# A change to a kernel

A Trainium2 kernel in raw Bass. Each change is traced through the code before it is run; then its result is given, and at the end why.

## The inputs

From the reference program:

~~~python
D_MODEL = 2048
BATCH = 1
SEQ = 256
DEPTH = 1
DEC_BATCH = 8
DEC_SEQ = 4
PAST_LEN = 1024
PAGE_SIZE = 128
A_HEADS = 8
A_DQK = 128
A_DV = 256
A_QK_W = A_HEADS * A_DQK
A_V_W = A_HEADS * A_DV
A_CHUNK = 64
GATE_CAP = 15.0
B_HEADS = 16
B_Q_LORA = 512
B_KV_LORA = 512
B_NOPE = 128
B_ROPE = 64
B_QK = B_NOPE + B_ROPE
B_V = 128
ROPE_THETA = 10000.0
Q_BLOCK = 128
ATTN_SCALE = B_QK ** -0.5
D_FF = 5632
CONV_W = 3
EPS = 1e-6
IN_SPLITS = (A_QK_W, A_QK_W, A_V_W, A_V_W, A_HEADS, A_HEADS, B_Q_LORA, B_KV_LORA, B_ROPE, D_MODEL, D_MODEL)
D_IN = sum(IN_SPLITS)
kernel_name = 'hybrid_mlstm_mla_convffn_step'
~~~

The reference program's inputs, by name, type and shape:

~~~text
x_prompt: float32 [1, 256, 2048]
x_sample: float32 [8, 4, 2048]
cache_kv_latent: float32 [1, 80, 128, 512]
cache_k_rope: float32 [1, 80, 128, 64]
state_mlstm_C: float32 [1, 8, 8, 128, 256]
state_mlstm_n: float32 [1, 8, 8, 128]
state_mlstm_m: float32 [1, 8, 8]
state_conv: float32 [1, 8, 2, 11264]
page_table: int32 [8, 8]
g_attn_norm: float32 [1, 2048]
w_in: float32 [1, 2048, 11344]
b_gates: float32 [1, 16]
g_q_a: float32 [1, 512]
w_uq: float32 [1, 512, 16, 192]
g_qk_nope_q: float32 [1, 128]
g_qk_rope_q: float32 [1, 32]
g_kv_a: float32 [1, 512]
w_uk: float32 [1, 512, 16, 128]
w_uv: float32 [1, 512, 16, 128]
g_qk_nope_k: float32 [1, 128]
g_qk_rope_k: float32 [1, 32]
g_mlstm_out: float32 [1, 2048]
w_branch_a: float32 [1, 2048, 2048]
w_branch_b: float32 [1, 2048, 2048]
w_out: float32 [1, 2048, 2048]
g_ffn_norm: float32 [1, 2048]
w_up: float32 [1, 2048, 11264]
w_conv: float32 [1, 3, 11264]
b_conv: float32 [1, 11264]
w_down: float32 [1, 5632, 2048]
~~~

## The kernel

This version passes the check below. Parts that the changes do not touch are left out, as marked.

~~~python
from contextlib import ExitStack
import numpy as np
import concourse.bass as bass
from concourse import mybir
F32 = mybir.dt.float32
F32R = mybir.dt.float32r
I32 = mybir.dt.int32
ALU = mybir.AluOpType
ACT = mybir.ActivationFunctionType
AX = mybir.AxisListType
P = 128
D = 2048
KC = D // P
S_P, NB, S_S = 256, 8, 4
# ... lines 15 to 18 left out
NPG = PAST // PAGE
NPOOL = 80
AH, DQK, DV = 8, 128, 256
BH, QL, KVL, NOPE, ROPE, BV = 16, 512, 512, 128, 64, 128
LC = KVL // P
# ... lines 24 to 42 left out
    def of(self, mul=1, add=0):
        if self.i is None:
            return self.c * mul + add
        return self.i * (self.step * mul) + (self.c * mul + add)
    def div(self, n, add=0, mul=1):
# ... lines 48 to 50 left out
    def mod(self, n):
        return self.c % n
def need(eng, sem, value):
    if isinstance(value, int) and value < 1:
        return
    eng.wait_ge(sem, value)
class Own:
    def __init__(self, sem):
        self.sem, self.count = sem, At(0)
    def step(self, eng, ins):
        ins.then_inc(self.sem, 1)
        self.count = self.count + 1
        eng.wait_ge(self.sem, self.count.of())
# ... lines 64 to 69 left out
def constants():
# ... lines 71 to 97 left out
    put("of_b", (r[:, None] // S_S == b[None, :]) * 1.0)
    put("first_of_b", (r[:, None] == S_S * b[None, :]) * 1.0)
    put("cols_of_b", np.broadcast_to((r[None, None, :] // S_S == b[None, :, None]) * 1.0, (P, NB, N_S)))
    put("pick", np.broadcast_to(np.eye(AH)[:, :, None], (AH, AH, P)))
    st = np.arange(S_S)
    put("new_seen", np.where((r[:, None, None] // S_S == b[None, :, None])
                             & (r[:, None, None] % S_S <= st[None, None, :]), 0, NEG))
# ... lines 105 to 108 left out
    pos[:N_S, 2] = PAST + np.arange(N_S) % S_S
# ... lines 110 to 114 left out
def build(nc, A, O):
    ctx = ExitStack()
    def sb(stack, name, shape, dt=F32):
        return stack.enter_context(nc.sbuf_tensor(name, shape, dt))
    def lasting(name):
        return ctx.enter_context(nc.semaphore(name))
    phase_sems = []
    def sem(name):
        phase_sems.append(nc.alloc_semaphore(name=name))
        return phase_sems[-1]
# ... lines 125 to 134 left out
    with ctx:
        bank = [ctx.enter_context(nc.psum_tensor(f"bank{i}", [P, 512], F32)) for i in range(8)]
# ... lines 137 to 150 left out
        def store(eng, dst, src, add=1):
            n_stored[0] += add
# ... lines 153 to 167 left out
        def w_load(sp, n, view, col, width=P, k0=0, kc=KC):
            need(sp, w_lo, n.of(1, -3))
            slot = stage[:, n.mod(4), :].rearrange("p (k m) -> p k m", m=P)
            src = view[:, k0:k0 + kc, bass.ds(col, width)]
            sp.dma_start(slot[:, 0:kc, 0:width], src).then_inc(w_landed[n.mod(4)], 16)
        def split_hi(act, n, width=P, kc=KC):
# ... lines 174 to 176 left out
            h = ws["hi"][:, n.mod(2), :].rearrange("p (k m) -> p k m", m=P)[:, 0:kc, 0:width]
            act.activation(h, a, ACT.Copy).then_inc(w_hi, 1)
        def split_lo(dve, n, width=P, kc=KC):
            need(dve, w_hi, n.of(1, 1))
            a = stage[:, n.mod(4), :].rearrange("p (k m) -> p k m", m=P)[:, 0:kc, 0:width]
            h = ws["hi"][:, n.mod(2), :].rearrange("p (k m) -> p k m", m=P)[:, 0:kc, 0:width]
            lo = ws["lo"][:, n.mod(2), :].rearrange("p (k m) -> p k m", m=P)[:, 0:kc, 0:width]
            dve.tensor_tensor(lo, a, h.bitcast(F32), ALU.subtract).then_inc(w_lo, 1)
        def block(pe, n, z, xH, xL, width=P, kc=KC, first=True, last=True):
# ... lines 186 to 189 left out
            for k in range(kc):
                hi = ws["hi"][:, n.mod(2), k * P:k * P + width]
                lo = ws["lo"][:, n.mod(2), k * P:k * P + width]
                pe.matmul(out, hi, xH(k), start=first and k == 0, stop=False)
                pe.matmul(out, hi, xL(k), start=False, stop=False)
                mm = pe.matmul(out, lo, xH(k), start=False, stop=last and k == kc - 1)
# ... lines 196 to 198 left out
        with ExitStack() as ph:
            rows = sb(ph, "gain_rows", [60, P])
            rows_zero, rows_in, rows_t = sem("rows_zero"), sem("rows_in"), sem("rows_t")
# ... lines 202 to 212 left out
                @blk.vector
                def _(dve):
                    dve.memset(rows[:], 0.0).then_inc(rows_zero, 1)
                    dve.wait_ge(rows_t, 1)
                    dve.tensor_copy(vec[:], bank[0][:, 0:60])
                @blk.tensor
                def _(pe):
                    pe.wait_ge(cst_in, 16)
                    pe.wait_ge(rows_in, 16 * 11)
                    pe.transpose(bank[0][:, 0:60], rows[:], ident[0:60, 0:60]).then_inc(rows_t, 1)
        kept = ctx.enter_context(ExitStack())
# ... lines 224 to 231 stand in the diff
        cnL = sb(kept, "cnL", [P, LC, P], F32R)
        lat_v = A["cache_kv_latent"][0]
        kr_v = A["cache_k_rope"][0]
        heads = kept.enter_context(ExitStack())
        ckvT = sb(heads, "ckvT", [P, LC, T])
        cqT = sb(heads, "cqT", [P, LC, T])
        zkr = sb(heads, "zkr", [ROPE + 2 * AH, T])
        page_in, uk_in = sem("page_in"), sem("uk_in")
        nm = {x: lasting("nm_" + x) for x in ("sq", "sum", "rt", "r", "y", "hi", "lo")}
        nm_calls = [0]
        def norm_parts(ph, tag):
            return dict(sq=sb(ph, "sq" + tag, [P, 2, T]), r=sb(ph, "r" + tag, [P, T]), y=sb(ph, "y" + tag, [P, 2, T]))
        class Norm:
            def __init__(self, buf, src, nch, gain, psum, H, L):
# ... lines 246 to 249 left out
                self.buf, self.src, self.n, self.gain, self.ps, self.H, self.L = buf, src, nch, gain, psum, H, L
            def add(self, pe, c):
                pe.wait_ge(nm["sq"], self.c0 + c + 1)
                pe.matmul(self.ps[:, 0:T], ones, self.buf["sq"][:, c % 2, :], start=c == 0,
                          stop=c == self.n - 1).then_inc(nm["sum"], 1)
            def tensor(self, pe):
                for c in range(self.n):
                    self.add(pe, c)
            def scalar(self, act, ready=lambda c: None):
# ... lines 259 to 265 left out
                act.activation(self.buf["r"][:], self.ps[:, 0:T], ACT.Sqrt, scale=1.0 / (self.n * P), bias=eps).then_inc(nm["rt"], 1)
                if self.H is not None:
                    for c in range(self.n):
                        act.wait_ge(nm["y"], self.c0 + c + 1)
                        act.activation(self.H[:, c, :], self.buf["y"][:, c % 2, :], ACT.Copy).then_inc(nm["hi"], 1)
            def vector(self, dve):
                dve.wait_ge(nm["rt"], self.k0 + 1)
                dve.reciprocal(self.buf["r"][:], self.buf["r"][:]).then_inc(nm["r"], 1)
                dve.wait_ge(nm["r"], self.k0 + 1)
                for c in range(self.n):
                    if self.H is not None:
                        if c >= 2:
                            dve.wait_ge(nm["lo"], self.lo0() + c - 1)
# ... lines 279 to 281 left out
                    dve.scalar_tensor_tensor(dst, self.src[:, c, :], vec[:, self.gain + c:self.gain + c + 1], self.buf["r"][:],
                                             ALU.mult, ALU.mult).then_inc(nm["y"], 1)
                    if self.H is not None and c >= 1:
                        self.low(dve, c - 1)
                if self.H is not None:
# ... lines 287 to 289 left out
            def low(self, dve, c):
                dve.wait_ge(nm["hi"], self.h0 + c + 1)
                dve.tensor_tensor(self.L[:, c, :], self.buf["y"][:, c % 2, :], self.H[:, c, :].bitcast(F32), ALU.subtract).then_inc(nm["lo"], 1)
        Norm.calls = 0
        splits = [0]
        def norm(buf, src, nch, gain, psum, H=None, L=None):
            x = Norm(buf, src, nch, gain, psum, H, L)
            x.h0 = splits[0]
            if H is not None:
# ... lines 299 to 308 left out
        gates_in = sem("gates_in")
        x_in, x_t, x_copied, x_ready = sem("x_in"), sem("x_t"), sem("x_copied"), sem("x_ready")
        W0 = ROPE + 2 * AH
        with ExitStack() as ph:
            xnH = sb(ph, "xnH_a", [P, KC, T], F32R)
            xnL = sb(ph, "xnL_a", [P, KC, T], F32R)
            ws["hi"] = sb(ph, "w_hi_a", [P, 2, KC * P], F32R)
            ws["lo"] = sb(ph, "w_lo_a", [P, 2, KC * P], F32R)
# ... lines 317 to 322 left out
            with nc.Block() as blk:
                @blk.sync
                def _(sp):
# ... lines 326 to 332 left out
                    sp.wait_ge(nm["lo"], KC)
# ... lines 334 to 337 left out
                def _(pe):
                    pe.wait_ge(x_in, 32)
                    for c in range(KC):
# ... lines 341 to 345 left out
                        if c >= 1:
                            nx.add(pe, c - 1)
                    nx.add(pe, KC - 1)
                    pe.wait_ge(nm["lo"], KC)
# ... lines 350 to 392 left out
        with ExitStack() as ph:
# ... lines 394 to 400 left out
            uq_in = [sem("uq_in0"), sem("uq_in1")]
            (q_mm, q_ev, q_m4, q_dif, q_rot, q_sq, q_ss, q_rt, q_rc, q_nrm, q_t, q_tev, q_zero) = (
                sem("q_" + x) for x in ("mm", "ev", "m4", "dif", "rot", "sq", "ss", "rt", "rc", "nrm", "t", "tev", "zero"))
            c_t, c_ev, c_rot = sem("c_t"), sem("c_ev"), sem("c_rot")
# ... lines 405 to 412 left out
            with nc.Block() as blk:
                @blk.sync
                def _(sp):
                    def load(g):
                        need(sp, q_mm, g.of(1, -1))
                        sp.dma_start(uq[:, g.mod(2)], uq_v[:, :, bass.ds(g.of() * GW, GW)]).then_inc(uq_in[g.mod(2)], 16)
# ... lines 419 to 517 left out
                def _(dve):
                    dve.memset(krg[:], 0.0).then_inc(q_zero, 1)
                    dve.memset(q_tok[:], 0.0).then_inc(q_zero, 1)
                    dve.scalar_tensor_tensor(gq[:, 0:1], vec[:, G_NQ:G_NQ + 1], SCALE, vec[:, G_NK:G_NK + 1], ALU.mult, ALU.mult).then_inc(q_zero, 1)
                    dve.scalar_tensor_tensor(gq[:, 1:2], vec[:, G_RQ:G_RQ + 1], SCALE, vec[:, G_RK:G_RK + 1], ALU.mult, ALU.mult).then_inc(q_zero, 1)
                    dve.wait_ge(c_ev, 2)
                    k1, k2 = krg[:, :, 0:h2], krg[:, :, h2:ROPE]
                    for j, (x, w) in enumerate(((k1, cos), (k2, sin), (k2, cos), (k1, sin))):
                        dve.tensor_tensor(rot[:, j, :, 0, :], x, w, ALU.mult).then_inc(c_rot, 1)
                    dve.wait_ge(c_rot, 4)
                    dve.tensor_tensor(krr[:, :, 0:h2], rot[:, 0, :, 0, :], rot[:, 1, :, 0, :], ALU.subtract).then_inc(q_dif, 1)
                    dve.tensor_tensor(krr[:, :, h2:], rot[:, 2, :, 0, :], rot[:, 3, :, 0, :], ALU.add).then_inc(q_dif, 1)
                    dve.wait_ge(q_dif, 2)
                    cb, sb_ = (x.unsqueeze(2).broadcast_to([P, 3, 2, h2]) for x in (cos, sin))
                    def rotate(g):
# ... lines 533 to 535 left out
                        for j, (x, w) in enumerate(((x1, cb), (x2, sb_), (x2, cb), (x1, sb_))):
                            dve.tensor_tensor(rot[:, j], x, w, ALU.mult).then_inc(q_m4, 1)
                        dve.wait_ge(q_m4, g.of(4, 4))
                        dve.tensor_tensor(x1, rot[:, 0], rot[:, 1], ALU.subtract).then_inc(q_rot, 1)
                        dve.tensor_tensor(x2, rot[:, 2], rot[:, 3], ALU.add).then_inc(q_rot, 1)
                    def scale(g):
                        dve.wait_ge(q_sq, g.of(1, 1))
                        dve.tensor_reduce(rq[:, g.mod(2), :].rearrange("p (t a) -> p t a", a=2), sqq[:], AX.X, ALU.add).then_inc(q_ss, 1)
# ... lines 544 to 547 left out
                        dve.tensor_tensor(q, q, rq[:, g.mod(2), :].unsqueeze(2).broadcast_to([P, 6, BQK]), ALU.mult).then_inc(q_nrm, 1)
# ... lines 549 to 555 left out
        with ExitStack() as ph:
# ... lines 557 to 563 left out
            (k_mm, k_ev, k_sq, k_ss, k_ad, k_rt, k_rc, k_sc, k_sr, k_t, k_tev, k_r2, k_s2) = (
                sem("k_" + x) for x in ("mm", "ev", "sq", "ss", "ad", "rt", "rc", "sc", "sr", "t", "tev", "r2", "s2"))
            u_t, u_ev, u_q, u_qev, u_qhi, u_cn = (sem("u_" + x) for x in ("t", "ev", "q", "qev", "qhi", "cn"))
            UNITS = [(t, g) for t in range(3) for g in range(4)]
            NTU = 8
            with nc.Block() as blk:
# ... lines 570 to 655 left out
                def _(dve):
# ... lines 657 to 665 left out
                    def absorbed(h):
                        dve.wait_ge(u_q, h + 1)
                        q_ = bank[6 + h % 2][:, 0:LC * N_S].rearrange("p (k b s) -> p k b s", k=LC, b=NB)
                        dve.tensor_copy(qlatH[:, :, :, h, :], q_).then_inc(u_qhi, 1)
                        dve.wait_ge(u_qhi, h + 1)
                        dve.tensor_tensor(qlatL[:, :, :, h, :], q_, qlatH[:, :, :, h, :].bitcast(F32), ALU.subtract).then_inc(u_qev, 1)
                    for u, (t, g) in enumerate(UNITS):
# ... lines 673 to 675 left out
                        dve.tensor_reduce(rkp[0:n, u % 2, :], sqk[0:n, u % 2, :].rearrange("p (a d) -> p a d", a=4), AX.X, ALU.add).then_inc(k_ss, 1)
                        dve.wait_ge(k_ss, u + 1)
                        dve.tensor_scalar(rkp[0:n, u % 2, :], rkp[0:n, u % 2, :], ssr2[0:n, t:t + 1], None, ALU.add).then_inc(k_ad, 1)
# ... lines 679 to 681 left out
                        else:
# ... lines 683 to 685 left out
                            dve.tensor_tensor(kk, kk, rkp[:, u % 2, :].unsqueeze(2).broadcast_to([P, 4, NOPE]), ALU.mult).then_inc(k_sc, 1)
                            need(dve, k_t, 2 * (u - 1))
                            dve.tensor_tensor(krh[:, u % 2], krr[:, t, :].unsqueeze(1).broadcast_to([P, 4, ROPE]),
                                              rkp[:, u % 2, :].unsqueeze(2).broadcast_to([P, 4, ROPE]), ALU.mult).then_inc(k_sr, 1)
# ... lines 690 to 692 left out
        with ExitStack() as ph:
# ... lines 694 to 701 left out
            uv_in = sem("uv_in")
            (e_q, e_v, e_vev, e_s, e_sm, e_mx, e_ex, e_rc, e_nm, e_t, e_tev, e_o, e_oev) = (
                sem("e_" + x) for x in ("q", "v", "vev", "s", "sm", "mx", "ex", "rc", "nm", "t", "tev", "o", "oev"))
            e_st = [sem("e_st0"), sem("e_st1")]
            PARTS = ((0, 128), (128, 384))
            seen = C("seen")
            with nc.Block() as blk:
                @blk.sync
                def _(sp):
                    for k in range(LC):
                        sp.dma_start(stage[:, k, :], A["w_uv"][0, k * P:(k + 1) * P].rearrange("c h d -> c (h d)")).then_inc(uv_in, 16)
                    def out(h):
                        sp.wait_ge(e_oev, h.of(1, 1))
                        sp.dma_start(hb_dram[:, bass.ds(h.of(), 1), 0:S_P].rearrange("p o t -> p (o t)"), ho[:, h.mod(2), :]).then_inc(e_st[h.mod(2)], 16)
# ... lines 716 to 721 left out
                def _(pe):
                    def scores(h):
# ... lines 724 to 732 left out
                        for t, (c0, c1) in enumerate(PARTS):
                            keys = slice(0, c1 - c0)
                            pe.matmul(bank[2 + a][:, c0:c1], qh[:, a, t * P:(t + 1) * P],
                                      KT[:, bass.ds(h.of(), 1), keys].rearrange("p o s -> p (o s)"), start=True, stop=False)
                            mm = pe.matmul(bank[2 + a][:, c0:c1], qrh[:, a, t * P:(t + 1) * P],
                                           krT[:, bass.ds(h.of(), 1), keys].rearrange("p o s -> p (o s)"), start=False, stop=True)
# ... lines 739 to 794 left out
                def _(dve):
                    def place(h):
                        a = h.mod(2)
                        need(dve, e_s, h.of(1, -1))
                        dve.tensor_copy(qh[:, a, :], qT[:, bass.ds(h.of(), 1), 0:S_P].rearrange("p o t -> p (o t)")).then_inc(e_q, 1)
                        dve.tensor_copy(qrh[:, a, :], qrT[:, bass.ds(h.of(), 1), 0:S_P].rearrange("p o t -> p (o t)")).then_inc(e_q, 1)
                    def soft(h):
# ... lines 802 to 804 left out
                        dve.tensor_tensor(sm[:, a, :], bank[2 + a][:, 0:3 * P], seen, ALU.add).then_inc(e_sm, 1)
                        dve.wait_ge(e_sm, h.of(1, 1))
                        for t, (c0, c1) in enumerate(PARTS):
                            dve.tensor_reduce(mx[:, a, t:t + 1], sm[:, a, c0:c1], AX.X, ALU.max, negate=True).then_inc(e_mx, 1)
                    def norm_(h):
# ... lines 810 to 813 left out
                        for t, (c0, c1) in enumerate(PARTS):
                            dve.tensor_scalar(sm[:, a, c0:c1], sm[:, a, c0:c1], sums[:, a, t:t + 1], None, ALU.mult).then_inc(e_nm, 1)
# ... lines 816 to 830 left out
        with ExitStack() as ph:
            NJ = NPG + 1
            HQ = BH * S_S
# ... lines 834 to 844 left out
            rk = sb(ph, "rk", [P, 2, NPG, BH])
            sc = sb(ph, "sc_s", [P, 2, NJ, HQ])
            scn = sb(ph, "scn", [N_S, NB, BH, S_S])
            mxp = sb(ph, "mxp", [P, 2, P])
            mxc = sb(ph, "mxc", [HQ, 2])
            mxw = sb(ph, "mxw", [HQ, 2, P])
            psums = sb(ph, "psums", [P, 2, HQ])
            rs = sb(ph, "rs", [HQ, 2])
            ol = sb(ph, "ol", [P, KVL])
            olat = sb(ph, "olat", [P, LC, BH, N_S])
            hs = sb(ph, "hs", [P, BH, N_S])
            krrT = sb(ph, "krrT", [ROPE, P])
            f_in = [[sem(f"f_in{b}_{j}") for j in range(2)] for b in range(2)]
# ... lines 858 to 866 stand in the diff
            def batches(body):
                body(At(0), False, False)
                body(At(1), True, False)
                def middle(i):
                    body(At(0, 2, i), True, False)
                    body(At(1, 2, i), True, False)
                def end():
                    body(At(NB - 2), True, False)
                    body(At(NB - 1), True, True)
                return middle, end
            with nc.Block() as blk:
                @blk.sync
                def _(sp):
                    def load(b, j):
                        v = sp.value_load(page[0:1, bass.ds(b.of(NPG, j), 1)], min_val=0, max_val=NPOOL - 1)
                        dst = latf[:, b.mod(2), j]
                        need(sp, f_o, b.of(NJ, j + 1 - 2 * NJ))
                        sp.dma_start(dst[:, 0:KVL], lat_v[bass.ds(v, 1)].rearrange("o p c -> (o p) c")).then_inc(f_in[b.mod(2)][j // HALF], 16)
                        sp.dma_start(dst[:, KVL:], kr_v[bass.ds(v, 1)].rearrange("o p c -> (o p) c")).then_inc(f_in[b.mod(2)][j // HALF], 16)
# ... lines 886 to 905 left out
                def _(pe):
                    def turn(b, j):
                        if j % HALF == 0:
                            pe.wait_ge(f_in[b.mod(2)][j // HALF], b.div(2, 1, 32 * HALF))
                        need(pe, f_lo, b.of(NPG, j))
                        need(pe, f_rt, b.of(NPG, j))
                        for k in range(LC):
                            pe.transpose(bank[4][:, k * P:(k + 1) * P], latf[:, b.mod(2), j, k * P:(k + 1) * P], ident)
                        pe.transpose(bank[7][0:ROPE, 0:P], latf[:, b.mod(2), j, KVL:], ident).then_inc(f_t, 1)
                    def keys(b, j):
                        a = j % 2
                        pe.wait_ge(f_lo, b.of(NPG, j + 1))
                        for g in range(4):
                            if b.i is None and b.c == 0 and j == 0:
                                pe.wait_ge(uk_lo, g + 1)
                            need(pe, n_sq, b.of(4 * NPG, 4 * j + g - 3))
                            cols = slice(g * GC, (g + 1) * GC)
                            for k in range(LC):
                                h, lo = latH[:, a, k * P:(k + 1) * P], latL[:, a, k * P:(k + 1) * P]
                                pe.matmul(bank[g][:], h, ukH[:, k, cols], start=k == 0, stop=False)
                                pe.matmul(bank[g][:], h, ukL[:, k, cols], start=False, stop=False)
                                mm = pe.matmul(bank[g][:], lo, ukH[:, k, cols], start=False, stop=k == LC - 1)
                            mm.then_inc(n_k, 1)
# ... lines 929 to 952 stand in the diff
                        pe.matmul(ps, krrT[:], qrS[:].rearrange("p h (b s) -> p b h s", b=NB), start=False, stop=True).then_inc(f_sn, 1)
                    def maxima(b):
                        pe.wait_ge(f_mxp, b.of(1, 1))
                        need(pe, f_oev, b.of(1))
                        pe.transpose(bank[6][:, 0:P], mxp[:, b.mod(2), :], ident).then_inc(f_mt, 1)
                    def spread(b):
                        pe.wait_ge(f_mw, b.of(1, 1))
                        pe.matmul(bank[6][:, P:P + HQ], mxw[:, b.mod(2), :], ident[0:HQ, 0:HQ], start=True, stop=True).then_inc(f_mb, 1)
                    def denominators(b):
                        pe.wait_ge(f_ps, b.of(1, 1))
                        pe.matmul(bank[6][0:HQ, 0:1], psums[:, b.mod(2), :], ones[:, 0:1], start=True, stop=True).then_inc(f_sum, 1)
                    def values(b, j0, j1):
# ... lines 965 to 967 left out
                        for j in range(j0, j1):
                            n = P if j < NPG else N_S
                            lat_ = latf[:, a, j, 0:KVL] if j < NPG else c_new[:]
                            pe.matmul(bank[6][0:HQ, :], sc[0:n, a, j, :], lat_, start=j == 0, stop=j == NJ - 1).then_inc(f_o, 1)
# ... lines 972 to 976 left out
                    def batch(b, post, last):
                        for j in range(NPG):
# ... lines 979 to 992 left out
                            if post and j == 5:
                                values(b - 1, 5, NJ)
                            if post and j == 6:
                                turn_out(b - 1)
                    pe.transpose(bank[6][0:ROPE, 0:N_S], krr[0:N_S, 2, :], ident[0:N_S, 0:N_S]).then_inc(f_kt, 1)
                    turn(At(0), 0)
                    pe.wait_ge(f_neg, 1)
# ... lines 1000 to 1007 left out
                    values(At(NB - 1), 0, NJ)
# ... lines 1009 to 1017 left out
                def _(act):
                    def hi(b, j):
                        act.wait_ge(f_t, b.of(NPG, j + 1))
                        need(act, f_s, b.of(NPG, j - 1))
                        act.activation(sqr[:, j % 2, :], latf[:, b.mod(2), j, KVL:], ACT.Square, accum_out=ssr[:, b.mod(2), j:j + 1])
                        act.activation(latH[:, j % 2, :], bank[4][:], ACT.Copy).then_inc(f_hi, 1)
                        act.activation(rT[:, j % 2, :], bank[7][0:ROPE, 0:P], ACT.Copy).then_inc(f_rt, 1)
# ... lines 1025 to 1029 left out
                    def root(b):
                        act.wait_ge(f_ra, b.of(1, 1))
                        act.activation(rk[:, b.mod(2)], rk[:, b.mod(2)], ACT.Sqrt, scale=1.0 / BQK, bias=eps).then_inc(f_rr, 1)
                    def exps(b):
                        a = b.mod(2)
                        act.wait_ge(f_sub, b.of(2, 2))
                        act.activation(sc[:, a, 0:NPG, :], sc[:, a, 0:NPG, :], ACT.Exp).then_inc(f_ex, 1)
                        act.activation(sc[0:N_S, a, NPG, :], sc[0:N_S, a, NPG, :], ACT.Exp).then_inc(f_ex, 1)
                    def batch(b, post, last):
                        for j in range(NPG):
                            if j + 1 < NPG:
                                hi(b, j + 1)
                            elif not last:
                                hi(b + 1, 0)
# ... lines 1044 to 1047 left out
                    act.wait_ge(f_kt, 1)
                    act.wait_ge(f_zero, 3)
                    act.activation(krrT[:, 0:N_S], bank[6][0:ROPE, 0:N_S], ACT.Copy).then_inc(f_neg, 1)
                    hi(At(0), 0)
# ... lines 1052 to 1061 left out
                        act.activation(hs[:, h, :], bank[h % 2][:, 0:N_S], ACT.Copy).then_inc(f_hev, 1)
                @blk.vector
                def _(dve):
                    dve.memset(krrT[:], 0.0).then_inc(f_zero, 1)
                    dve.memset(mxp[:], 0.0).then_inc(f_zero, 1)
                    dve.memset(ol[:], 0.0).then_inc(f_zero, 1)
                    dve.wait_ge(f_zero, 3)
                    def lo(b, j):
                        dve.wait_ge(f_hi, b.of(NPG, j + 1))
                        dve.tensor_tensor(latL[:, j % 2, :], bank[4][:], latH[:, j % 2, :].bitcast(F32), ALU.subtract).then_inc(f_lo, 1)
                    def sums(b, j):
                        for g in range(4):
# ... lines 1074 to 1091 stand in the diff
                        dve.wait_ge(f_m8, b.of(1, 1))
                        dve.wait_ge(f_snc, b.of(1, 1))
                        dve.tensor_tensor(mxp[0:N_S, a, 0:HQ], mxp[0:N_S, a, 0:HQ], sc[0:N_S, a, NPG, :], ALU.max).then_inc(f_mxp, 1)
                    def maxima(b):
                        a = b.mod(2)
                        dve.wait_ge(f_mt, b.of(1, 1))
                        dve.tensor_reduce(mxc[:, a:a + 1], bank[6][0:HQ, 0:P], AX.X, ALU.max).then_inc(f_mc, 1)
                        dve.wait_ge(f_mc, b.of(1, 1))
                        dve.tensor_copy(mxw[:, a, :], mxc[:, a:a + 1].broadcast_to([HQ, P])).then_inc(f_mw, 1)
                    def less(b):
                        a = b.mod(2)
                        dve.wait_ge(f_mb, b.of(1, 1))
                        mb = bank[6][:, P:P + HQ]
                        dve.tensor_tensor(sc[:, a, 0:NPG, :], sc[:, a, 0:NPG, :], mb.unsqueeze(1).broadcast_to([P, NPG, HQ]), ALU.subtract).then_inc(f_sub, 1)
                        dve.tensor_tensor(sc[0:N_S, a, NPG, :], sc[0:N_S, a, NPG, :], mb[0:N_S], ALU.subtract).then_inc(f_sub, 1)
                    def total(b):
                        a = b.mod(2)
                        dve.wait_ge(f_ex, b.of(2, 2))
                        dve.tensor_reduce(psums[:, a, :], sc[:, a, 0:NPG, :].rearrange("p j q -> p q j"), AX.X, ALU.add).then_inc(f_p8, 1)
                        dve.wait_ge(f_p8, b.of(1, 1))
                        dve.tensor_tensor(psums[0:N_S, a, :], psums[0:N_S, a, :], sc[0:N_S, a, NPG, :], ALU.add).then_inc(f_ps, 1)
                    def inverse(b):
                        dve.wait_ge(f_sum, b.of(1, 1))
                        dve.reciprocal(rs[:, b.mod(2):b.mod(2) + 1], bank[6][0:HQ, 0:1]).then_inc(f_rs, 1)
                    def out(b):
                        a = b.mod(2)
                        dve.wait_ge(f_o, b.of(NJ, NJ))
                        dve.wait_ge(f_rs, b.of(1, 1))
                        need(dve, f_ot, b.of(1))
                        dve.tensor_scalar(ol[0:HQ, :], bank[6][0:HQ, :], rs[:, a:a + 1], None, ALU.mult).then_inc(f_ol, 1)
                    def out_turned(b):
                        dve.wait_ge(f_ot, b.of(1, 1))
                        for k in range(LC):
                            ins = dve.tensor_copy(olat[:, k, :, bass.ds(b.of(S_S), S_S)],
                                                  bank[6][:, k * P:k * P + HQ].rearrange("p (h s) -> p h s", s=S_S))
                        ins.then_inc(f_oev, 1)
                    def batch(b, post, last):
                        for j in range(NPG):
                            if j + 1 < NPG:
                                lo(b, j + 1)
# ... lines 1132 to 1137 stand in the diff
                                less(b - 1)
                            if post and j == 2:
                                total(b - 1)
                            if post and j == 3:
                                inverse(b - 1)
                            if post and j == 5:
                                out(b - 1)
                            if post and j == 6:
                                out_turned(b - 1)
                        scale(b)
                    lo(At(0), 0)
# ... lines 1149 to 1152 left out
                    dve.wait_ge(f_sn, 1)
                    dve.tensor_tensor(scn[:], bank[5][0:N_S, :].rearrange("p (b h s) -> p b h s", b=NB, h=BH),
                                      rk_new[0:N_S].unsqueeze(1).unsqueeze(3).broadcast_to([N_S, NB, BH, S_S]), ALU.mult).then_inc(f_sn1, 1)
                    dve.wait_ge(f_sn1, 1)
                    dve.tensor_tensor(scn[:], scn[:], new_seen.unsqueeze(2).broadcast_to([N_S, NB, BH, S_S]), ALU.add).then_inc(f_scn, 1)
# ... lines 1158 to 1167 left out
        kept.close()
# ... lines 1169 to 1180 left out
        ws["hi"] = sb(ctx, "w_hi_b", [P, 2, KC * P], F32R)
        ws["lo"] = sb(ctx, "w_lo_b", [P, 2, KC * P], F32R)
# ... lines 1183 to 1191 left out
        with ExitStack() as ph:
# ... lines 1193 to 1206 left out
            g_in, g_pe, g_act, g_cp, g_a, g_row, g_red = (sem("g_" + x) for x in ("in", "pe", "act", "cp", "a", "row", "red"))
            vo = dve_own
            with nc.Block() as blk:
                @blk.sync
                def _(sp):
                    sp.dma_start(gb[:], A["b_gates"].broadcast_to([P, 2 * AH])).then_inc(g_in, 16)
                    for s in range(S_S):
                        sp.dma_start(m0s[s:N_S:S_S, :], A["state_mlstm_m"][0]).then_inc(g_in, 16)
# ... lines 1215 to 1221 left out
                    store(sp, O["mlstm_m_s"][0], m_out[0:N_S:S_S, 1, :])
# ... lines 1223 to 1267 left out
                def _(dve):
# ... lines 1269 to 1275 left out
                    dve.tensor_tensor(g3[:], gate_tok[:], gb[:].unsqueeze(1).broadcast_to([P, 3, 2 * AH]), ALU.add).then_inc(g_cp, 1)
# ... lines 1277 to 1281 left out
                    dve.tensor_tensor(ga[:], li[:], nb_[:, 0:3, :], ALU.add).then_inc(g_a, 1)
# ... lines 1283 to 1286 left out
                    for h in range(AH):
# ... lines 1288 to 1293 left out
                        dve.tensor_reduce(Me[:, 0, h:h + 1], row[:, 0:S_P], AX.X, ALU.max).then_inc(g_red, 1)
# ... lines 1295 to 1314 left out
                    dve.tensor_tensor(decm[:], dif[0:N_S, 7, :].unsqueeze(1).broadcast_to([N_S, NB, AH]),
                                      C("first_of_b").unsqueeze(2).broadcast_to([N_S, NB, AH]), ALU.mult).then_inc(g_a, 1)
                    dve.wait_ge(g_pe, 5)
                    dve.tensor_copy(decb[:].rearrange("p b h -> p (b h)"), bank[1][:, 0:NB * AH])
        with ExitStack() as ph:
# ... lines 1320 to 1341 left out
            H = {x: sem("h_" + x) for x in names}
            c_in = [sem("c_in0"), sem("c_in1")]
            c_out = [sem("c_out0"), sem("c_out1")]
            cp_out = [sem("cp_out0"), sem("cp_out1")]
# ... lines 1346 to 1359 left out
            with nc.Block() as blk:
                @blk.sync
                def _(sp):
                    def heads_(h, n, blocks, chain):
# ... lines 1364 to 1367 left out
                        sp.dma_start(Cs[:, a, :, 0:DV], A["state_mlstm_C"][0][:, bass.ds(h.of(), 1)].rearrange("b o d v -> d (b o) v")).then_inc(c_in[a], 16)
# ... lines 1369 to 1381 left out
                def _(pe):
                    def step(h, j):
# ... lines 1384 to 1406 left out
                        if j == 2:
                            pe.wait_ge(H["vc1"], h.of(2, 2))
                            pe.wait_ge(H["sc"], h.of(2, 2))
# ... lines 1410 to 1448 left out
                def _(act):
# ... lines 1450 to 1470 left out
                    def step(h, j):
                        a = h.mod(2)
                        if j == 0:
# ... lines 1474 to 1477 left out
                            act.activation(nmr[:], neg_MT[:], ACT.Copy, scale=ident[0:AH, bass.ds(h.of(), 1)]).then_inc(H["nmr"], 1)
# ... lines 1479 to 1484 left out
                        if j == 2:
                            act.wait_ge(H["num"], h.of(1, 1))
                            need(act, H["dn"], h.of(7))
                            act.activation(dws[:], bank[5][0:N_S, 0:DVE_], ACT.Copy, scale=gws[:, bass.ds(h.of(), 1)]).then_inc(H["ds"], 1)
# ... lines 1489 to 1494 left out
                            act.activation(ssm[:], ssm[:], ACT.Sqrt, scale=1.0 / DV, bias=eps).then_inc(H["rt"], 1)
                        if j == 3:
                            for c in range(2):
                                act.wait_ge(H["y"], h.of(2, c + 1))
                                act.activation(haH[:, bass.ds(h.of(2, c), 1), :].rearrange("p o t -> p (o t)"), yh[:, c, :], ACT.Copy).then_inc(H["H"], 1)
# ... lines 1500 to 1503 left out
                            act.dma_start(O["mlstm_C_p"][0, 0, bass.ds(h.of(), 1)].rearrange("o d v -> (o d) v"), Cp[:, a, 0:DV]).then_inc(cp_out[a], 16)
                            act.activation(n_all[:, bass.ds(h.of(), 1)], Cp[:, a, DV:], ACT.Copy).then_inc(H["nall"], 1)
                        if j == 5:
                            act.wait_ge(H["csu"], h.of(NB, NB))
                            act.dma_start(O["mlstm_C_s"][0][:, bass.ds(h.of(), 1)].rearrange("b o d v -> d (b o) v"), Cs[:, a, :, 0:DV]).then_inc(c_out[a], 16)
# ... lines 1509 to 1521 left out
                def _(pool):
                    def step(h, j):
                        if j == 0:
# ... lines 1525 to 1527 left out
                            pool.tensor_tensor(qm[:], qT_[:, a, S_P:].unsqueeze(1).broadcast_to([P, NB, N_S]),
                                               C("cols_of_b").rearrange("p (b s) -> p b s", b=NB), ALU.mult).then_inc(H["qm"], 1)
                            pool.wait_ge(H["kw"], h.of(3, 3))
                            need(pool, H["cs"], h.of(NB))
                            pool.tensor_tensor(km[:], kw[0:N_S, 2, :].unsqueeze(1).broadcast_to([N_S, NB, DQK]),
                                               C("of_b").unsqueeze(2).broadcast_to([N_S, NB, DQK]), ALU.mult).then_inc(H["km"], 1)
# ... lines 1534 to 1538 left out
                def _(dve):
                    def step(h, j):
                        a = h.mod(2)
                        col = bass.ds(h.of(), 1)
                        if j == 0:
# ... lines 1544 to 1546 left out
                            for t, (q0, n) in enumerate(TILES):
                                dve.tensor_scalar(kw[0:n, t, :], bank[4][0:n, t * P:(t + 1) * P], gwk[0:n, t, col], None, ALU.mult).then_inc(H["kw"], 1)
                            dve.wait_ge(c_in[a], h.div(2, 1, 16))
                            dve.tensor_copy(Cs[:, a, :, DV:].rearrange("p b o -> p (b o)"), nT[:, :, col].rearrange("p b o -> p (b o)")).then_inc(H["nc"], 1)
                        if j == 1:
                            dve.wait_ge(H["nm"], h.of(1, 1))
                            nm_ = bank[6]
                            dve.scalar_tensor_tensor(W[:, 0:S_P], nm_[:, 0:S_P], ga[:, 0, col], seen_t, ALU.add, ALU.min).then_inc(H["w"], 1)
                            dve.scalar_tensor_tensor(W[:, S_P:3 * P], nm_[:, P:S_P], ga[:, 1, col], seen_t[:, 0:P], ALU.add, ALU.min).then_inc(H["w"], 1)
                            dve.scalar_tensor_tensor(W[0:N_S, 3 * P:], nm_[0:N_S, S_P:T], ga[0:N_S, 2, col], seen_t_s, ALU.add, ALU.min).then_inc(H["w"], 1)
                            dve.wait_ge(H["ex"], h.of(2, 2))
                            dve.tensor_tensor(sc_[:, 0:3 * P], bank[5][:, 0:3 * P], W[:, 0:3 * P], ALU.mult).then_inc(H["sc"], 1)
                            dve.tensor_tensor(sc_[0:N_S, 3 * P:], bank[5][0:N_S, 3 * P:3 * P + N_S], W[0:N_S, 3 * P:], ALU.mult).then_inc(H["sc"], 1)
                        if j == 2:
                            dve.wait_ge(H["ds"], h.of(1, 1))
                            dve.tensor_tensor(ns[:], bank[7][0:N_S, 0:DVE_], dws[:], ALU.add).then_inc(H["dn"], 1)
# ... lines 1563 to 1702 left out
        def attention_parts(ph):
            def hi(act):
# ... lines 1705 to 1707 left out
            def lo(dve):
# ... lines 1709 to 2051 left out
~~~

## The check

Each version is built for the chip and then run in the instruction-level simulator with its race detector on. The run must end, and the outputs must be finite and agree with the reference within bounds. A version can fail by a data race, a semaphore race, a deadlock, NaN or inf, wrong values, a read of memory that it has not written, or a refusal by the build. The simulator fills memory that was never written with NaN and refuses most reads of bytes that still belong to an earlier tile. The race detector takes semaphore waits and drains, with what follows from them, as order. Queue order serves between TensorE's matmuls and transposes, except in the row-tile case below; on another engine it does not order a compute instruction's write after an earlier compute instruction's read, whatever the distance. It also counts as data races, when nothing orders them, two engines on one PSUM bank and 32-partition quadrant, reads included; two matmuls from different row tiles of one tiling mode into one bank and quadrant; and two Pool instructions in which different Q7 cores both read or both write the same 16 partitions, the cores being counted from each operand's start partition. A wait on an engine's compute instruction covers its earlier compute instructions. Most reads of SBUF or PSUM bytes last written under another tensor's name are refused, padding included.

## Change 1, to the kernel above

~~~diff
--- before.py
+++ after.py
@@ -224,8 +224,8 @@
         page = sb(kept, "page", [1, NB * NPG], I32)
         c_new = sb(kept, "c_new", [N_S, KVL])
         qrS = sb(kept, "qrS", [ROPE, BH, N_S])
-        qlatH = sb(kept, "qlatH", [P, LC, NB, BH, S_S], F32R)
-        qlatL = sb(kept, "qlatL", [P, LC, NB, BH, S_S], F32R)
+        qlat = sb(kept, "qlat", [P, LC, NB, 2, BH, S_S], F32R)
+        qlatH, qlatL = qlat[:, :, :, 0], qlat[:, :, :, 1]
         krr = sb(kept, "krr", [P, 3, ROPE])
         rk_new = sb(kept, "rk_new", [P, BH])
         cnH = sb(kept, "cnH", [P, LC, P], F32R)
@@ -858,9 +858,9 @@
             uk_land = [sem(f"uk_land{g}") for g in range(4)]
             uk_hi, uk_lo = sem("uk_hi"), sem("uk_lo")
             n_k, n_sq, n_red = (sem("n_" + x) for x in ("k", "sq", "red"))
-            (f_kt, f_neg, f_zero, f_sn, f_sn1, f_scn, f_t, f_hi, f_rt, f_lo, f_s, f_ra, f_rr, f_rc, f_sev, f_snc, f_m8, f_mxp,
+            (f_kt, f_fold, f_neg, f_zero, f_sn, f_sn1, f_scn, f_t, f_hi, f_rt, f_lo, f_s, f_ra, f_rr, f_rc, f_sev, f_snc, f_m8, f_mxp,
              f_mt, f_mc, f_mw, f_mb, f_sub, f_ex, f_p8, f_ps, f_sum, f_o, f_rs, f_ol, f_ot, f_oev, f_h, f_hev) = (
-                sem("f_" + x) for x in ("kt", "neg", "zero", "sn", "sn1", "scn", "t", "hi", "rt", "lo", "s", "ra", "rr", "rc", "sev", "snc",
+                sem("f_" + x) for x in ("kt", "fold", "neg", "zero", "sn", "sn1", "scn", "t", "hi", "rt", "lo", "s", "ra", "rr", "rc", "sev", "snc",
                                         "m8", "mxp", "mt", "mc", "mw", "mb", "sub", "ex", "p8", "ps", "sum", "o", "rs", "ol", "ot", "oev", "h", "hev"))
             new_seen = C("new_seen").rearrange("p (b s) -> p b s", b=NB)
             uk_v = A["w_uk"][0].rearrange("(k p) h d -> p k (h d)", p=P)
@@ -929,24 +929,21 @@
                     def scores(b, j):
                         a = j % 2
                         pe.wait_ge(f_rt, b.of(NPG, j + 1))
-                        if j == 0:
-                            if b.i is None and b.c == 0:
-                                pe.wait_ge(f_scn, 1)
-                            need(pe, f_sev, b.of(1))
-                        ps = bank[5][:, j * HQ:(j + 1) * HQ]
+                        if b.i is None and b.c == 0 and j == 0:
+                            pe.wait_ge(f_scn, 1)
+                        need(pe, f_fold, b.of(NPG, j - 3))
+                        both = bank[5][:, j % 4 * 2 * HQ:(j % 4 + 1) * 2 * HQ]
+                        ps = both[:, 0:HQ]
                         for k in range(LC):
                             h, lo = latH[:, a, k * P:(k + 1) * P], latL[:, a, k * P:(k + 1) * P]
-                            qh_ = qlatH[:, k, bass.ds(b.of(), 1)].rearrange("p o h s -> p (o h s)")
-                            ql_ = qlatL[:, k, bass.ds(b.of(), 1)].rearrange("p o h s -> p (o h s)")
-                            pe.matmul(ps, h, qh_, start=k == 0, stop=False)
-                            pe.matmul(ps, h, ql_, start=False, stop=False)
-                            pe.matmul(ps, lo, qh_, start=False, stop=False)
+                            pe.matmul(both, h, qlat[:, k, bass.ds(b.of(), 1)].rearrange("p o t h s -> p (o t h s)"), start=k == 0, stop=False)
+                            pe.matmul(ps, lo, qlat[:, k, bass.ds(b.of(), 1), 0].rearrange("p o h s -> p (o h s)"), start=False, stop=False)
                         pe.matmul(ps, rT[:, a, :], qrS[:, :, bass.ds(b.of(S_S), S_S)], start=False, stop=True).then_inc(f_s, 1)
                     def new_scores():
                         ps = bank[5][:]
                         for k in range(LC):
-                            qh_ = qlatH[:, k].rearrange("p b h s -> p (b h s)")
-                            ql_ = qlatL[:, k].rearrange("p b h s -> p (b h s)")
+                            qh_ = qlatH[:, k].rearrange("p b h s -> p b (h s)")
+                            ql_ = qlatL[:, k].rearrange("p b h s -> p b (h s)")
                             pe.matmul(ps, cnH[:, k, :], qh_, start=k == 0, stop=False)
                             pe.matmul(ps, cnH[:, k, :], ql_, start=False, stop=False)
                             pe.matmul(ps, cnL[:, k, :], qh_, start=False, stop=False)
@@ -1074,18 +1071,23 @@
                             dve.wait_ge(n_sq, b.of(4 * NPG, 4 * j + g + 1))
                             dve.tensor_reduce(rk[:, b.mod(2), j, g * 4:g * 4 + 4], sq[:, g % 2, :].rearrange("p (h d) -> p h d", d=NOPE), AX.X,
                                               ALU.add).then_inc(n_red, 1)
+                    def fold(b, j):
+                        if j == 0:
+                            need(dve, f_o, b.of(NJ, -NJ))
+                        dve.wait_ge(f_s, b.of(NPG, j + 1))
+                        both = bank[5][:, j % 4 * 2 * HQ:(j % 4 + 1) * 2 * HQ].rearrange("p (t q) -> p q t", t=2)
+                        dve.tensor_reduce(sc[:, b.mod(2), j, :], both, AX.X, ALU.add).then_inc(f_fold, 1)
                     def scale(b):
                         a = b.mod(2)
+                        fold(b, NPG - 1)
                         dve.wait_ge(n_red, b.of(4 * NPG, 4 * NPG))
                         dve.tensor_tensor(rk[:, a], rk[:, a], ssr[:, a, :].unsqueeze(2).broadcast_to([P, NPG, BH]), ALU.add).then_inc(f_ra, 1)
                         dve.wait_ge(f_rr, b.of(1, 1))
                         dve.reciprocal(rk[:, a], rk[:, a]).then_inc(f_rc, 1)
                         dve.wait_ge(f_rc, b.of(1, 1))
-                        need(dve, f_o, b.of(NJ, -NJ))
-                        dve.wait_ge(f_s, b.of(NPG, NPG))
-                        dve.tensor_tensor(sc[:, a, 0:NPG, :].rearrange("p j (h s) -> p (j h) s", s=S_S),
-                                          bank[5][:].rearrange("p (x s) -> p x s", s=S_S),
-                                          rk[:, a].rearrange("p j h -> p (j h)").unsqueeze(2).broadcast_to([P, NPG * BH, S_S]), ALU.mult).then_inc(f_sev, 1)
+                        dve.wait_ge(f_fold, b.of(NPG, NPG))
+                        x_ = sc[:, a, 0:NPG, :].rearrange("p j (h s) -> p (j h) s", s=S_S)
+                        dve.tensor_tensor(x_, x_, rk[:, a].rearrange("p j h -> p (j h)").unsqueeze(2).broadcast_to([P, NPG * BH, S_S]), ALU.mult).then_inc(f_sev, 1)
                         dve.tensor_copy(sc[0:N_S, a, NPG, :], scn[:, bass.ds(b.of(), 1)].rearrange("p o h s -> p (o h s)")).then_inc(f_snc, 1)
                         dve.wait_ge(f_sev, b.of(1, 1))
                         dve.tensor_reduce(mxp[:, a, 0:HQ], sc[:, a, 0:NPG, :].rearrange("p j q -> p q j"), AX.X, ALU.max).then_inc(f_m8, 1)
@@ -1132,6 +1134,8 @@
                             elif not last:
                                 lo(b + 1, 0)
                             sums(b, j)
+                            if j >= 1:
+                                fold(b, j - 1)
                             if post and j == 0:
                                 maxima(b - 1)
                             if post and j == 1:
~~~

### Trace

**Step 1. The hunks, in order.**
- Kept buffers: `qlatH` and `qlatL`, each `[P, LC, NB, BH, S_S]` F32R, become one tensor `qlat` `[P, LC, NB, 2, BH, S_S]` with two views.
- Semaphores: `f_fold` is added to both name lists, second in each.
- `scores`: bank 5 becomes a ring of four slots of 2·HQ = 128 columns. The per-batch wait on `f_sev` goes, and a per-page wait on `f_fold` comes. Three matmuls per k become two.
- `new_scores`: the moving views become `p b (h s)`.
- DVE: a new `fold(b, j)` reduces a bank 5 slot into `sc[:, a, j, :]`. `scale` calls `fold(b, NPG - 1)`, drops its own `f_o` and `f_s` waits, waits on `f_fold`, and multiplies `sc` in place.
- DVE `batch`: `fold(b, j - 1)` runs after `sums(b, j)` for j ≥ 1.

**Step 2. The merged tensor.** Each old tensor holds 4·8·16·4 = 2048 elements, 8192 bytes per partition. The new one holds 4096 elements, 16384 bytes, so the space is unchanged. `absorbed` writes `qlatH[:, :, :, h, :]`, now with steps 1024 (k), 128 (b) and 1 (s), and likewise the low half. Both halves go through views of `qlat`, so every byte that `scores` reads under `qlat` was written under that name. In `"p o t h s -> p (o t h s)"` the steps are t 64, h 4, s 1, which merge into 128 contiguous columns. In `new_scores` b now steps 128 while h and s merge to 64, which matches the rearrangement chosen. The neighbouring `krrT` matmul already passes a multi-dimensional moving operand to the same flat `ps`.

**Step 3. The arithmetic of a slot.** For j = 0, `both` is columns 0:128 and `ps` is 0:64. The first matmul, `start=k == 0`, puts hi·qH in 0:64 and hi·qL in 64:128. The lo·qH and rope products add only to 0:64. `fold` views the slot as `"p (t q) -> p q t"` and adds over t, giving hi·qH + lo·qH + rope + hi·qL, the old sum. The Trainium skill says `first_mm` clears the bits of the whole 2 KiB bank and not its data, so slots already finished keep their values. No other group is open in bank 5 during a page, since PE issues one page's matmuls together. Values hold. The upper 64 columns receive no `stop=True`; the skill says `last_mm` has no observable effect on hardware.

**Step 4. Waits for slot reuse and deadlock.** `need(pe, f_fold, b.of(NPG, j - 3))`: for b = 0, pages 0 to 3 ask for at most 0 and skip; page 4 asks for 1, the fold of page 0 in the same slot. Page 7 asks for 4. For b = 1, page 0 asks for 5, the fold of page 4. So each slot is folded before it is overwritten. DVE reaches `fold(0, 0)` in its iteration 1, well before PE needs it for page 4. No cycle appears in these lines.

**Step 5. The `sc` slots.** `fold` at j = 0 keeps `need(dve, f_o, b.of(NJ, -NJ))`: b = 2 asks for 9, all of batch 0's value matmuls, which read the same `sc` half. The in-place multiply waits for `f_fold` at 8b + 8, so the DVE read follows every DVE write. `f_sev` still orders the maximum. These close.

**Step 6. Who is in bank 5 at once?** The ring separates columns, but all 512 columns lie in one bank, and both PE and DVE touch all four quadrants. The Trainium skill's PSUM page states that TensorE writing and VectorE reading one bank and quadrant collide even at disjoint columns. The old code let DVE read bank 5 only in `scale`, after `f_s` reached 8b + 8, and let PE return only after `need(pe, f_sev, b.of(1))`. That exclusion is removed. Is there another chain that keeps `fold(b, j-1)` apart from a later page's `scores`?

`fold(0, j-1)` waits for `f_s` ≥ j, which ends page j-1 only. `scores(0, j)` waits for `f_rt` and for `f_fold` ≥ j-3, the fold of page j-4. Neither names the other. With j = 2: DVE reads slot 1, columns 128:256, after `f_s` ≥ 2; PE may write slot 2, columns 256:384, with `f_fold` asking for -1, which is skipped.

**Step 7. Could the other waits supply the order?** PE's `batch` body, the order of `turn`, `keys` and `scores`, is partly left out, so the possible orders are tested.

DVE runs `lo(b, j+1)`, `sums(b, j)`, `fold(b, j-1)`, then `lo(b, j+2)`. `sums(b, j)` waits for `n_sq` ≥ 4j+4, which presumably follows `keys(b, j)`; the ACT squaring lines are left out.

- `keys(j)` before `scores(j)`: `sums(j)` can finish as soon as `keys(j)` is squared, while PE proceeds to `scores(j)`. `fold(j-1)` then meets it.
- `scores(j)` before `keys(j)`: `scores(j)` is covered by the wait on `n_sq`. The next, `scores(j+1)`, needs `f_rt` ≥ j+2, from `hi(j+1)`. That `hi` asks for `f_t` and `f_s`, not for the fold. `keys(j+1)` asks for `f_lo` ≥ j+2, posted by `lo(j+1)`, which precedes `fold(j-1)` on DVE. So `scores(j+1)` is unordered with it.
- `scores` one page behind: `scores(j)` after `keys(j+1)`. That `keys` asks for `n_sq` up to 4j+4 only, so again nothing reaches past `fold(j-1)`.

The first printed PE wait that does imply `fold(j-1)` is `f_lo` ≥ j+3, in `keys(j+2)` or `turn(j+3)`. With one `keys` and one `scores` per page, a `scores` falls before it in each order.

**Step 8. The remaining places.** At a batch's end `fold(b, 7)` runs inside `scale(b)`, while `scores(b+1, 0)` asks only for `f_fold` ≥ 8b+5: the same overlap. `new_scores` is read into `scn` before `f_scn`, on which the first `scores` still waits, so that pair is ordered.

**Step 9. Weighing.** Layout, values, reuse of slots and the `sc` hand-off hold. The bank is shared without order between PE writes and DVE reads, from the first batch on. It is a missing order, not dependent on timing for a detector that follows semaphores. The left-out PE body could save it only with an extra wait not visible here. The forecast is a PSUM bank conflict in bank 5, between `fold` and a later page's `scores`.

Verdict before the run: it fails with a data race (chance of passing: 4 in 100).

### Result

The version failed with a data race.

~~~text
PsumBankConflict: PSUM bank conflict (core 0): DVE READ(bank5) and the earlier PE WRITE(bank5) both use PSUM bank 5, partitions 0-31, and nothing orders them: the earlier instruction is PE instruction #1366 and engine DVE is only synchronized with PE instructions through #1358.
Prior Instruction I-3681 :  PE Matmult out=[dt.float32@bank5_set+128:[[512, 128], [1, 64]]] in=[dt.float32r@qlat_set+3072:[[4096, 128], [1, 64]], dt.float32r@latL_set+896:[[1024, 128], [1, 128]]] start_tensor_calc=False stop_tensor_calc=False tile_size=(128, 128) tile_position=(0, 0) 
Current Instruction I-8522 : DVE TensorReduce wait:S[f_s]>=1 out=[dt.float32@sc_s_set:[[1152, 128], [1, 64]]] in=[dt.float32@bank5_set:[[512, 128], [1, 64], [64, 2]]] op=AluOpType.add axis=AxisListType.X  update:S[f_fold]++1
~~~

## Trying a fix

Step 6 found this fault: the DVE read is `fold(0, 0)`, counted by `f_s` ≥ 1, and PE #1366 is the last `lo` matmul of `scores(0, 1)`, beyond #1358. `scores` must wait for the preceding page's fold, because bank 5, not a slot, is the unit.

~~~diff
--- before.py
+++ after.py
@@ -932,5 +932,5 @@
                         if b.i is None and b.c == 0 and j == 0:
                             pe.wait_ge(f_scn, 1)
-                        need(pe, f_fold, b.of(NPG, j - 3))
+                        need(pe, f_fold, b.of(NPG, j))
                         both = bank[5][:, j % 4 * 2 * HQ:(j % 4 + 1) * 2 * HQ]
                         ps = both[:, 0:HQ]
~~~

`scores(b, j)` now follows `fold(b, j - 1)`, across batch ends too, while each fold still follows its page's `f_s`. The new risk is deadlock: the fold stands behind `lo(b, j + 1)` and `sums(b, j)`. The message's #1358, just before `scores(0, 1)`, suggests that `turn` and `keys` come first on PE, so both can finish. The left-out places of the post-processing calls remain a smaller risk. Chance of passing: 88 in 100.

The patched version passed the check.

The pass confirms that waiting for `fold(b, j - 1)` removes the conflict and brings no deadlock; the patched version was not run on a chip. This cures the fault. It gives up the overlap of one page's scores with the preceding page's fold, so the four slots no longer serve a purpose, and one would do. The forecast's place for `turn` and `keys` on PE was inferred from the message's #1358, since the PE `batch` lines are left out.

## Why change 1 failed

The deciding rule is the check's own, and the skill's PSUM page agrees: a TensorE write and a VectorE read of one bank and quadrant need an order, whatever their columns. Before the change, `need(pe, f_sev, b.of(1))` kept PE out during the reads in `scale`, and `f_s` at 8b + 8 kept DVE out during a batch's scores.

A chip would be harmed where the two overlap: the page reports `PSUM_COLLISION` and wrong read data even for disjoint columns.

The trace in hindsight. The forecast was right, and for the real cause. Steps 6 and 7 decided it; the message's pair is the case j = 1.

Step 6 is false in "The old code let DVE read bank 5 only in `scale`": DVE also reads `bank[5][0:N_S, :]` into `scn` after `f_sn`, as step 8 itself notes.

Step 7 tested three guessed orders because the PE `batch` lines are left out. The result fits `keys(j)` before `scores(j)`. Step 8's overlap at a batch's end rests on those lines too, since an early `maxima(b)` could order it through `f_mxp`; the message does not name it. In the patched version `scores(b+1, 0)` asks for 8b + 8, so that door is closed there.

To carry over. When a PSUM bank is cut into a ring of column slots so that TensorE fills one while VectorE reads another, check order by bank and quadrant: every write must be ordered, by a wait or by what follows from one, before or after every read of the same bank and quadrant, not only the reads of its own slot.
